# Two-layer hybrid trunk: conv, FFN, spatial gating, top-two mixture of experts

A Trainium2 kernel in raw Bass, and a series of changes to it. Each change is traced through the code, then its result is given.

The kernel streams weight units by DMA from `sp` into a seven-slot `ring`. `act` copies each half of a `split` unit into `w_hi`, `dve` subtracts that from the ring into `w_lo`, and `pe` multiplies with both; `landed`, `hi_ready`, `lo_ready` and `half_used` carry the hand-over. In the mixture-of-experts stage `pe`, `act` and `dve` loop over `items` (the experts plus overflow items): `choose` on `dve` builds one-hot columns, `pick` on `pe` gathers tokens into PSUM, `modulate_item` on `act` writes `xe32`, and `modulate_extra` and `split_item` on `dve` prepare the operands of the next item. An item may carry up to 32 extra rows, for which `pe` also reads the ring slot directly. Buffers of successive stages share one 80 KiB arena, and every order between engines comes from explicit semaphore counts.

## The inputs

The reference program's inputs, by name, type and shape:

~~~text
x: float32 [1, 256, 1024]
c: float32 [1, 1024]
positions: int32 [1, 256]
ada_w: float32 [2, 1024, 6144]
ada_b: float32 [2, 6144]
ln_g: float32 [2, 2, 1024]
ln_b: float32 [2, 2, 1024]
conv_w_in: float32 [1, 1024, 2048]
conv_dw: float32 [1, 31, 1024]
conv_dw_b: float32 [1, 1024]
conv_ln_g: float32 [1, 1024]
conv_ln_b: float32 [1, 1024]
conv_w_out: float32 [1, 1024, 1024]
sgu_w_in: float32 [1, 1024, 4096]
sgu_b_in: float32 [1, 4096]
sgu_ln_g: float32 [1, 2048]
sgu_ln_b: float32 [1, 2048]
sgu_w_s: float32 [1, 8, 128, 128]
sgu_b_s: float32 [1, 8, 128]
sgu_w_out: float32 [1, 2048, 1024]
gdn_w_in: float32 [0, 1024, 4112]
gdn_conv: float32 [0, 4, 3072]
gdn_a_log: float32 [0, 8]
gdn_dt_bias: float32 [0, 8]
gdn_norm_g: float32 [0, 128]
gdn_w_out: float32 [0, 1024, 1024]
mla_w_in: float32 [0, 1024, 832]
mla_q_norm_g: float32 [0, 512]
mla_kv_norm_g: float32 [0, 256]
mla_w_uq: float32 [0, 512, 1536]
mla_w_ukv: float32 [0, 256, 2048]
mla_w_out: float32 [0, 1024, 1024]
ffn_w_in: float32 [1, 1024, 7168]
ffn_w_out: float32 [1, 3584, 1024]
moe_router: float32 [1, 1024, 8]
moe_w_in: float32 [1, 8, 1024, 7168]
moe_w_out: float32 [1, 8, 3584, 1024]
~~~

## The kernel

This version passes the check below. Parts that the changes do not touch are left out, as marked.

~~~python
from contextlib import ExitStack
import concourse.bass as bass
from concourse import mybir
ALU = mybir.AluOpType
ACT = mybir.ActivationFunctionType
F32 = mybir.dt.float32
F32R = mybir.dt.float32r
I32 = mybir.dt.int32
U32 = mybir.dt.uint32
P = 128
BANK = 512
SLOTS = 7
UNIT = 2048
HALF = UNIT // 2
def hybrid_trunk(nc, x, c, ada_w, ada_b, ln_g, ln_b, conv_w_in, conv_dw, conv_dw_b, conv_ln_g,
                 conv_ln_b, conv_w_out, sgu_w_in, sgu_b_in, sgu_ln_g, sgu_ln_b, sgu_w_s, sgu_b_s,
                 sgu_w_out, ffn_w_in, ffn_w_out, moe_router, moe_w_in, moe_w_out, out):
    _, S, D = x.shape
    NT = S // P
    KC = D // P
    F = ffn_w_out.shape[1]
    NJ = F // BANK
    FC = F // P
    E = moe_router.shape[2]
    TAPS = conv_dw.shape[1]
    PADL = TAPS - 1
    HS = sgu_w_out.shape[1]
    HC = HS // P
    G = sgu_w_s.shape[1]
    GW = HS // G
    DEPTH = ada_w.shape[0]
    ALPHA = (2 * DEPTH) ** 0.25
    SEG = 6
    ADB = SEG * D // BANK
    XS = 32
    CAP = P + XS
    NCOL = E + 4
    INU = 4 * NJ
    OUTU = FC // 2
    FFU = INU + OUTU
    DVE_CH = 5
    DIAGS = (KC - DVE_CH) * TAPS
    assert S <= 2 * CAP and E * CAP >= S and 4 * (CAP + 1) > 2 * S
    assert NT == 2 and KC == 8 and FC % 4 == 0 and FFU % SLOTS == 0 and SEG * D // P == 48
    def in_unit(w, col, kh):
        return w.rearrange("(k p) n -> p k n", p=P)[:, 4 * kh:4 * kh + 4, col:col + BANK]
    def out_unit(w, m):
        return w.rearrange("(k p) n -> p k n", p=P)[:, 2 * m:2 * m + 2, :]
    units, ada_at, split_at = [], [], []
    def add_ada(layer, b):
        for kh in range(2):
            ada_at.append(len(units))
            units.append(("ada", len(ada_at) - 1, in_unit(ada_w[layer], b * BANK, kh)))
    def add_split(ap):
        split_at.append(len(units))
        units.append(("split", len(split_at) - 1, ap))
# ... lines 57 to 64 left out
    CONV_OUT = len(split_at)
    for m in range(KC // 2):
        add_split(out_unit(conv_w_out[0], m))
    FFN = len(split_at)
# ... lines 69 to 75 left out
    SGU = len(split_at)
# ... lines 77 to 79 left out
    SGU_OUT = len(split_at)
    for m in range(HC // 2):
        add_split(out_unit(sgu_w_out[0], m))
    MOE = len(split_at)
    MOE_AT = len(units)
    assert MOE_AT % SLOTS == 0 and MOE % 2 == 0
    with ExitStack() as ctx:
        def sem(name):
            return ctx.enter_context(nc.semaphore(name))
        def sb(name, shape, dt=F32):
            return ctx.enter_context(nc.sbuf_tensor(name, shape, dt))
# ... lines 91 to 118 left out
        ps = ctx.enter_context(nc.psum_tensor("ps", [P, 8, BANK], F32))
        ARENA = 80
        sb("arena", [P, ARENA * 256])
        base = nc.sbuf_base - ARENA * 1024
        def at(kib, name, shape, dt=F32):
            return nc.alloc_sbuf_tensor_at(name, shape, dt, offset=int(base + kib * 1024))
# ... lines 125 to 148 left out
        hid_lo = at(52, "hid_lo", [P, FC, S], F32R)
        vv = at(24, "vv", [P, NT, HS])
        uu = at(40, "uu", [P, NT, HS])
        s_lng = at(56, "s_lng", [P, HS])
        s_lnb = at(64, "s_lnb", [P, HS])
        brow = at(72, "brow", [P, 2, BANK])
        uT_hi = at(0, "uT_hi", [P, HC, S], F32R)
        uT_lo = at(56, "uT_lo", [P, HC, S], F32R)
        acc = at(0, "acc", [P, NT, D])
        oneh = at(22, "oneh", [P, NT, CAP])
        ggate = at(9, "ggate", [P, NT, P])
        ggT = at(10, "ggT", [P, 2 * NT, P])
        xe32 = at(24, "xe32", [P, KC, P])
        xe_hi = at(28, "xe_hi", [P, KC, P], F32R)
        xe_lo = at(32, "xe_lo", [P, KC, P], F32R)
        eh_hi = at(36, "eh_hi", [P, FC, P], F32R)
        eh_lo = at(50, "eh_lo", [P, FC, P], F32R)
        ye = at(64, "ye", [P, D])
        e_sil = at(68, "e_sil", [P, 1, BANK])
        e_hid = at(70, "e_hid", [P, 1, BANK])
        hidx_T = at(16, "hidx_T", [P, FC, XS])
        xx = at(20, "xx", [P, KC, XS])
        ggx = at(21, "ggx", [P, NT, P])
        yex = at(72, "yex", [P, D])
        silx = at(76, "silx", [P, P])
        hidx = at(76.5, "hidx", [P, P])
        iotax = at(77.5, "iotax", [P, P])
        small_at = [12 * 1024]
        def small(name, cols, dt=F32):
            t = nc.alloc_sbuf_tensor_at(name, [P, *cols], dt, offset=base + small_at[0])
            n = 4
            for d in cols:
                n *= d
            small_at[0] += (n + 31) // 32 * 32
            assert small_at[0] <= 16 * 1024
            return t
# ... lines 185 to 203 left out
        XF = 8
        meta = small("meta", [XF + 1 + NCOL])
        metai = small("metai", [XF + 1 + NCOL], I32)
        landed = [sem(f"landed{i}") for i in range(SLOTS)]
        x_landed, vec_landed, misc_landed = sem("x_landed"), sem("vec_landed"), sem("misc_landed")
        rows_landed, gb_landed = sem("rows_landed"), sem("gb_landed")
        sln_landed = sem("sln_landed")
        brow_landed = [sem("brow_landed0"), sem("brow_landed1")]
        stored = sem("stored")
        lo_seen = sem("lo_seen")
        consts, pool_step, ws_masked = sem("consts"), sem("pool_step"), sem("ws_masked")
        hi_ready, lo_ready, half_used = sem("hi_ready"), sem("lo_ready"), sem("half_used")
        ada_used, ada_copied, ada_sums, ada_out = sem("ada_used"), sem("ada_copied"), sem("ada_sums"), sem("ada_out")
        vec_ps, vec_out, ws_ps, ws_out = sem("vec_ps"), sem("vec_out"), sem("ws_ps"), sem("ws_out")
        csil_ready, modb_ready, iota_ready = sem("csil_ready"), sem("modb_ready"), sem("iota_ready")
        pad_zero = sem("pad_zero")
        xT_ps, h32_out, h_ready = sem("xT_ps"), sem("h32_out"), sem("h_ready")
        sig_out, glu_out, diag_ready, diag_used = sem("sig_out"), sem("glu_out"), sem("diag_ready"), sem("diag_used")
        taps_out, dconv_out = sem("taps_out"), sem("dconv_out")
# ... lines 223 to 231 left out
        logit_ps, mdif, mgate, mask_ready, rank_ps, meta_ready = (
            sem(n) for n in ("logit_ps", "mdif", "mgate", "mask_ready", "rank_ps", "meta_ready"))
        pick_ready, picked_ps, xe32_out, xe_ready = (
            sem(n) for n in ("pick_ready", "picked_ps", "xe32_out", "xe_ready"))
        ggT_ps, ggT_out, ye_ready, spread_ps, acc_out = (
            sem(n) for n in ("ggT_ps", "ggT_out", "ye_ready", "spread_ps", "acc_out"))
        dve_step, dve_turn, dve_last = sem("dve_step"), sem("dve_turn"), sem("dve_last")
        SB = ((6, 7), (4, 5))
        XB = (4, 2)
        PB = (0, 2, 3)
        YB = (6, 0)
        def flat(t):
            return t.rearrange("p a b -> p (a b)")
        def tok(t):
            return slice(t * P, (t + 1) * P)
        def wait_landed(eng, pos):
            eng.wait_ge(landed[pos % SLOTS], 16 * (pos // SLOTS + 1))
        block = ctx.enter_context(nc.Block())
        @block.sync
        def _(sp):
            for r0, n, vec in ((0, 48, ada_b[0]), (48, 48, ada_b[1]), (96, 8, c[0]), (104, 8, conv_dw_b[0]),
                               (112, 8, conv_ln_g[0]), (120, 8, conv_ln_b[0])):
                sp.dma_start(vecs[r0:r0 + n, :], vec.rearrange("(j p) -> j p", p=P)).then_inc(vec_landed, 16)
            sp.dma_start(vecs2[0:24, :], ln_g.rearrange("l n (j p) -> (l n j) p", p=P)[0:24, :]).then_inc(vec_landed, 16)
            sp.dma_start(vecs2[24:48, :], ln_b.rearrange("l n (j p) -> (l n j) p", p=P)[0:24, :]).then_inc(vec_landed, 16)
            for pos, (kind, n, src) in enumerate(units):
                if pos >= SLOTS:
                    k0, n0, _ = units[pos - SLOTS]
                    if k0 == "ada":
                        sp.wait_ge(ada_used, n0 + 1)
                    else:
                        sp.wait_ge(lo_ready, 2 * n0 + 2)
                dst = ring[:, pos % SLOTS, :].rearrange("p (k n) -> p k n", k=src.shape[1])
                sp.dma_start(dst, src).then_inc(landed[pos % SLOTS], 16)
                if pos == 1:
                    sp.dma_start(xs[:, :, :], x[0].rearrange("(t p) d -> p t d", p=P)).then_inc(x_landed, 16)
            w_in = moe_w_in[0].rearrange("e (k p) n -> e p k n", p=P)
            w_out = moe_w_out[0].rearrange("e (k p) n -> e p k n", p=P)
            def expert(e, i, wholly):
                for u in range(FFU):
                    h = 2 * (MOE + u - SLOTS) + 2
                    if wholly is None:
                        sp.wait_ge(half_used, i * (2 * FFU) + h)
                    else:
                        sp.wait_ge(lo_ready, i * (2 * FFU) + h)
                        sp.sem_inc(lo_seen, 1)
                        sp.wait_ge(half_used, (i * (2 * FFU) + wholly[u >= SLOTS]) + (h - 4))
                    if u < INU:
                        j, part, kh = u // 4, (u % 4) // 2, u % 2
                        src = w_in[bass.ds(e, 1), :, 4 * kh:4 * kh + 4, part * F + j * BANK:part * F + (j + 1) * BANK]
                    else:
                        src = w_out[bass.ds(e, 1), :, 2 * (u - INU):2 * (u - INU) + 2, :]
                    k = src.shape[2]
                    src = src.rearrange("e p k n -> (e p) k n")
                    dst = ring[:, u % SLOTS, :].rearrange("p (k n) -> p k n", k=k)
                    sp.dma_start(dst, src).then_inc(landed[u % SLOTS], 16)
            def freed(i):
                return [sp.value_load(metai[0:1, bass.ds(i + (XF + v), 1)], min_val=0, max_val=1) * 4
                        for v in range(2)]
            expert(0, 0, None)
            sp.wait_ge(meta_ready, 1)
            with sp.Fori(1, E) as i:
                expert(i, i, freed(i))
            items = sp.value_load(metai[0:1, 4:5], min_val=E, max_val=NCOL - 1)
            with sp.If(items > E):
                with sp.Fori(E, items) as i:
                    e = sp.value_load(metai[0:1, bass.ds(i - E, 1)], min_val=0, max_val=E - 1)
                    expert(e, i, freed(i))
                sp.nop()
            for t in range(NT):
                sp.wait_ge(x_ready, 2 * 3 + t + 1)
                sp.dma_start(out[0, tok(t), :], xs[:, t, :]).then_inc(stored, 16)
            sp.wait_ge(stored, 16 * NT)
        @block.gpsimd
        def _(pool):
            pool.memset(ident[:, :], 0.0).then_inc(pool_step, 1)
            pool.memset(ones[:, :], 1.0).then_inc(pool_step, 1)
            pool.memset(tri[:, :], 0.0).then_inc(pool_step, 1)
            pool.memset(sel4[:, :], 0.0).then_inc(pool_step, 1)
            pool.iota(iota_i[:, :], pattern=[[1, P]], base=0, channel_multiplier=0).then_inc(pool_step, 1)
            pool.wait_ge(pool_step, 5)
            pool.affine_select(out=ident[:, :], in_=ident[:, :], compare_op=ALU.not_equal, fill=1.0, base=0,
# ... lines 314 to 316 left out
            for row, seg, layer in ((g1row[:, :], 2, 0), (g2row[:, 0, :], 5, 0), (g2row[:, 1, :], 5, 1)):
                pool.dma_start(row, ada_b[layer, seg * D:(seg + 1) * D].partition_broadcast(P)).then_inc(gb_landed, 16)
            pool.dma_start(lng[:, :], ln_g[0, 0].partition_broadcast(P)).then_inc(rows_landed, 16)
            pool.dma_start(lnb[:, :], ln_b[0, 0].partition_broadcast(P)).then_inc(rows_landed, 16)
            pool.wait_ge(misc_landed, 64)
            pool.affine_select(out=wsm[:, :, :], in_=wsr[:, :, :], compare_op=ALU.is_ge, fill=0.0, base=0,
# ... lines 323 to 330 left out
            def norm_rows(q):
                pool.wait_ge(rows_used, q)
                pool.dma_start(lng[:, :], ln_g[q // 2, q % 2].partition_broadcast(P)).then_inc(rows_landed, 16)
                pool.dma_start(lnb[:, :], ln_b[q // 2, q % 2].partition_broadcast(P)).then_inc(rows_landed, 16)
            norm_rows(1)
            pool.dma_start(g1row[:, :], ada_b[1, 2 * D:3 * D].partition_broadcast(P)).then_inc(gb_landed, 16)
# ... lines 337 to 348 left out
        def _(pe):
            def three(o, a_hi, a_lo, b_hi, b_lo, start, stop):
                nc.tensor.matmul(o, a_hi, b_hi, start=start, stop=False)
                nc.tensor.matmul(o, a_hi, b_lo, start=False, stop=False)
                return nc.tensor.matmul(o, a_lo, b_hi, start=False, stop=stop)
# ... lines 354 to 374 left out
            def turn_x(q, t):
                if q:
                    pe.wait_ge(x_ready, 2 * (q - 1) + t + 1)
                for k in range(KC):
                    mm = nc.tensor.transpose(ps[:, XB[t] + k // 4, (k % 4) * P:(k % 4 + 1) * P],
                                             xs[:, t, tok(k)], ident[:, :])
                mm.then_inc(xT_ps, 1)
            def out_unit_rows(h, hb, a_hi, a_lo, kc, nt, first, last, extra=None):
                pe.wait_ge(lo_ready, h + 1)
                for t in range(nt):
                    for dh in range(2):
# ... lines 386 to 388 left out
                if extra is not None:
                    mm = extra_out(extra, hb % 2, kc)
                mm.then_inc(half_used, 1)
            def in_half_rows(hb, a_hi, a_lo, k0, t, bank):
                for kk in range(2):
# ... lines 394 to 445 left out
            def swiglu(h0, c0, nt, a_hi, a_lo, hid, e_hi, e_lo, after, extra=False):
                for u in range(FFU):
                    j, b_part, kh = u // 4, (u % 4) // 2, u % 2
                    if nt == NT and u < 2:
                        if u == 0:
                            first_block(h0, 1)
                    elif nt == NT and u >= FFU - 2:
                        if u == FFU - 2:
                            last_rows(h0 + (2 * FFU - 4), e_hi, e_lo, FC)
                    elif u < INU:
                        if kh == 0:
                            pe.wait_ge(hid_out if b_part else silu_out, c0 + j)
                        for s in range(2):
                            in_unit_rows(h0 + (2 * u + s), (2 * u + s) % 4, a_hi, a_lo, 4 * kh + 2 * s, nt,
                                         2 * b_part, u % SLOTS if extra else None)
                    else:
                        for s in range(2):
                            kc = 2 * (u - INU) + s
                            if kc % 4 == 0:
                                pe.wait_ge(hidT_lo, c0 + (kc // 4 + 1))
                            if u == INU and s == 0:
                                pe.wait_ge(silu_out, c0 + NJ)
                            out_unit_rows(h0 + (2 * u + s), (2 * u + s) % 4, e_hi, e_lo, kc, nt,
                                          kc == 0, kc == FC - 1, u % SLOTS if extra else None)
                    if u % 4 == 1 and 5 <= u <= INU + 1:
                        j = (u - 5) // 4
                        pe.wait_ge(hid_out, c0 + (j + 1))
                        pe.wait_ge(hidT_lo, c0 + j)
                        for t in range(nt):
                            for f in range(4):
                                mm = nc.tensor.transpose(ps[:, 4 + t, f * P:(f + 1) * P], hid[:, t, tok(f)],
                                                         ident[:, :])
                        if nt == 1:
                            mm = nc.tensor.transpose(ps[:, 5, 0:P], hidx[:, :], ident[:, :])
                        mm.then_inc(hidT_ps, 1)
                    after(u)
# ... lines 482 to 509 left out
            for i in range(8):
# ... lines 511 to 513 left out
                for s in range(2):
                    h = 2 * i + s
                    pe.wait_ge(lo_ready, h + 1)
                    for ch in range(4):
                        for kk in range(2):
                            k = 4 * kh + 2 * s + kk
                            w = slice(kk * BANK + ch * P, kk * BANK + (ch + 1) * P)
                            mm = three(ps[:, 4 * part + ch, 0:S], w_hi[:, h % 4, w], w_lo[:, h % 4, w],
                                       hT_hi[:, k, :], hT_lo[:, k, :], k == 0, k == KC - 1)
                    mm.then_inc(half_used, 1)
            pe.wait_ge(glu_out, 2)
            for n in range(4, ADB):
# ... lines 526 to 534 left out
            for n, ch in enumerate(order):
                if n in (0, 5):
                    pe.wait_ge(taps_out, 2 if n == 0 else 5)
                if n == 2:
                    pe.wait_ge(dconv_out, KC - DVE_CH)
# ... lines 540 to 581 left out
            for r in range(2 * NT * 2):
                t, m = r % 2, r // 2
                pe.wait_ge(gated, NT if r else NT)
                if r >= 4:
                    pe.wait_ge(uT_lo_out, r - 3)
# ... lines 587 to 607 left out
            nc.tensor.matmul(ps[:, 7, 0:E], tri[:, :], mask[:, 0, :], start=True, stop=True)
            nc.tensor.matmul(ps[:, 7, E:2 * E], ones[:, :], mask[:, 0, :], start=True, stop=False)
            nc.tensor.matmul(ps[:, 7, E:2 * E], tri[:, :], mask[:, 1, :], start=False, stop=True)
            nc.tensor.matmul(ps[:, 7, 2 * E:3 * E], ones[:, :], mask[:, 0, :], start=True, stop=False)
            nc.tensor.matmul(ps[:, 7, 2 * E:3 * E], ones[:, :], mask[:, 1, :], start=False, stop=True)\
                .then_inc(rank_ps, 1)
            def pick():
                for k in range(KC):
                    for t in range(NT):
                        mm = nc.tensor.matmul(ps[:, PB[k // 3], (k % 3) * CAP:(k % 3 + 1) * CAP],
                                              xs[:, t, tok(k)], oneh[:, t, :], start=(t == 0), stop=(t == NT - 1))
                mm.then_inc(picked_ps, 1)
            def spread(extra):
                for t in range(NT):
                    for dh in range(2):
                        cols = slice(dh * BANK, (dh + 1) * BANK)
                        mm = nc.tensor.matmul(ps[:, SB[t][dh], :], ggT[:, t, :], ye[:, cols], start=True,
                                              stop=not extra)
                        if extra:
                            mm = nc.tensor.matmul(ps[:, SB[t][dh], :], ggT[:, NT + t, :], yex[:, cols],
                                                  start=False, stop=True)
                mm.then_inc(spread_ps, 1)
            def spread_last(flag):
                with pe.If(flag > 0):
                    spread(True)
                with pe.Else():
                    spread(False)
                pe.nop()
# ... lines 636 to 639 left out
            with pe.Fori(0, items) as i:
                was_extra = pe.value_load(metai[0:1, bass.ds(i + XF, 1)], min_val=0, max_val=1)
                is_extra = pe.value_load(metai[0:1, bass.ds(i + (XF + 1), 1)], min_val=0, max_val=1)
                def between(u):
# ... lines 644 to 656 left out
                    if u == INU - 1:
                        pe.wait_ge(ggT_out, i + 1)
                pe.wait_ge(xe_ready, i + 1)
                h0, c0 = i * (2 * FFU) + 2 * MOE, i * NJ + NJ
                with pe.If(is_extra > 0):
# ... lines 662 to 669 left out
        def _(act):
            def split(pos_slot, landed_count, h, hb, first):
                if first:
                    act.wait_ge(landed[pos_slot], landed_count)
                return nc.scalar.activation(w_hi[:, hb, :], ring[:, pos_slot, (hb % 2) * HALF:(hb % 2 + 1) * HALF],
                                            ACT.Copy).then_inc(hi_ready, 1)
            def split_unit(n):
                pos = split_at[n]
                for s in range(2):
                    h = 2 * n + s
                    if h >= 4:
                        act.wait_ge(half_used, h - 3)
                    split(pos % SLOTS, 16 * (pos // SLOTS + 1), h, h % 4, s == 0)
            def ada_copy(n, bank):
                act.wait_ge(ada_used, 2 * n + 2)
                if n:
                    act.wait_ge(ada_sums, n)
                nc.scalar.activation(modrow[:, :], ps[:, bank, :], ACT.Copy).then_inc(ada_copied, 1)
            def modulate(q, gain, shift, tiles=(0, 1)):
                for t in tiles:
                    act.wait_ge(xT_ps, 2 * q + t + 1)
# ... lines 691 to 698 left out
            def deviation(q, t):
                act.wait_ge(var_ready, 2 * q + t + 1)
                nc.scalar.activation(dev[:, t:t + 1], var[:, t:t + 1], ACT.Sqrt).then_inc(dev_ready, 1)
# ... lines 702 to 708 left out
            def swiglu(h0, c0, nt, unit, sil, e_hi, after):
                for u in range(FFU):
                    unit(u)
                    if u % 4 == 3 and u < INU:
                        j = (u - 3) // 4
                        act.wait_ge(half_used, h0 + 2 * (4 * j + 2))
                        act.wait_ge(hid_out, c0 + j)
                        op = nc.scalar.activation(sil[:, 0:nt, :], ps[:, 0:nt, :], ACT.Silu)
                        if nt == 1:
                            op = nc.scalar.activation(silx[:, :], ps[:, 1, 0:P], ACT.Silu)
                        op.then_inc(silu_out, 1)
                    if u % 4 == 3 and 7 <= u <= INU + 3:
                        j = (u - 7) // 4
                        act.wait_ge(hidT_ps, c0 + (j + 1))
                        if nt == 1:
                            nc.scalar.activation(hidx_T[:, 4 * j:4 * j + 4, :],
                                                 ps[:, 5, 0:P].rearrange("p (k n) -> p k n", k=4), ACT.Copy)
                        for t in range(nt):
                            op = nc.scalar.activation(e_hi[:, 4 * j:4 * j + 4, tok(t)],
                                                      ps[:, 4 + t, :].rearrange("p (k n) -> p k n", k=4), ACT.Copy)
                        op.then_inc(hidT_hi, 1)
                    after(u)
# ... lines 731 to 746 left out
            for i in range(2, 8):
                split_unit(i)
                if i % 4 == 3:
                    blk = i // 4
                    act.wait_ge(half_used, 8 * blk + 4)
                    if blk:
                        act.wait_ge(glu_out, 1)
# ... lines 754 to 781 left out
            def ffn_unit(u):
                if u >= 2:
                    split_unit(FFN + u)
            def ada_between(u):
                if u % 2 and 0 <= (u - 3) // 2 < ADB and u >= 3:
                    ada_copy(ADB + (u - 3) // 2, 6)
            swiglu(2 * FFN, 0, NT, ffn_unit, f_sil, hid_hi, ada_between)
            next_stage(1, SGU)
            def gelu(q):
                act.wait_ge(zb_out, q + 1)
                z = vv if q < 4 else uu
                nc.scalar.activation(z[:, :, (q % 4) * BANK:(q % 4 + 1) * BANK],
                                     z[:, :, (q % 4) * BANK:(q % 4 + 1) * BANK], ACT.Gelu).then_inc(gelu_out, 1)
# ... lines 795 to 810 left out
            def moe_unit(i):
                def unit(u):
                    for s in range(2):
                        act.wait_ge(half_used, i * (2 * FFU) + (2 * (MOE + u) + s - 3))
                        split(u % SLOTS, i * (16 * FFU // SLOTS) + 16 * ((MOE_AT + u) // SLOTS + 1), None,
                              (2 * u + s) % 4, s == 0)
                return unit
            deviation(2, 0)
            modulate(3, ab[:, 2, 0, :], ab[:, 2, 1, :], (0,))
            deviation(2, 1)
            modulate(3, ab[:, 2, 0, :], ab[:, 2, 1, :], (1,))
            act.wait_ge(mdif, 1)
            nc.scalar.activation(tgate[:, :, 0:1], tdif[:, :, :], ACT.Sigmoid, scale=-1.0).then_inc(mgate, 1)
            nc.scalar.activation(tgate[:, :, 1:2], tdif[:, :, :], ACT.Sigmoid).then_inc(mgate, 1)
            def modulate_item():
                for k in range(KC):
                    op = nc.scalar.activation(xe32[:, k, :], ps[:, PB[k // 3], (k % 3) * CAP:(k % 3) * CAP + P],
                                              ACT.Identity, bias=ab[:, 2, 1, k:k + 1], scale=ab[:, 2, 0, k:k + 1])
                op.then_inc(xe32_out, 1)
            act.wait_ge(picked_ps, 1)
            modulate_item()
            act.wait_ge(meta_ready, 1)
            items = act.value_load(metai[0:1, 4:5], min_val=E, max_val=NCOL - 1)
            with act.Fori(0, items) as i:
                def between(u):
                    if u == 6:
# ... lines 837 to 839 left out
                    if u == INU + 5:
                        act.wait_ge(picked_ps, i + 2)
                        modulate_item()
                swiglu(i * (2 * FFU) + 2 * MOE, i * NJ + NJ, 1, moe_unit(i), e_sil, eh_hi, between)
# ... lines 844 to 848 left out
        def _(dve):
            steps = [0]
            def link(ins):
                steps[0] += 1
                ins.then_inc(dve_step, 1)
                dve.wait_ge(dve_step, steps[0])
            def split_unit(n):
                for s in range(2):
                    h = 2 * n + s
                    dve.wait_ge(hi_ready, h + 1)
                    if h >= 4:
                        dve.wait_ge(half_used, h - 3)
                    nc.vector.tensor_tensor(w_lo[:, h % 4, :],
                                            ring[:, split_at[n] % SLOTS, s * HALF:(s + 1) * HALF],
                                            w_hi[:, h % 4, :].bitcast(F32), ALU.subtract).then_inc(lo_ready, 1)
            def ada_take(n, bank):
                layer, b = n // ADB, n % ADB
                dve.wait_ge(ada_sums, n + 1)
                if b // 2 in (2, 5):
                    row = g1row[:, :] if b // 2 == 2 else g2row[:, layer, :]
                    row = row[:, (b % 2) * BANK:(b % 2 + 1) * BANK]
                    dve.wait_ge(gb_landed, 64 if layer else 48)
                    op = nc.vector.scalar_tensor_tensor(out=row, in0=ps[:, bank, :], scalar=1.0, in1=row,
                                                        op0=ALU.add, op1=ALU.add)
# ... lines 873 to 877 left out
            def split_h(q, t):
                dve.wait_ge(h32_out, 2 * q + t + 1)
                link(nc.vector.tensor_copy(hT_hi[:, :, tok(t)], h32[:, :, tok(t)]))
                nc.vector.tensor_tensor(hT_lo[:, :, tok(t)], h32[:, :, tok(t)],
                                        hT_hi[:, :, tok(t)].bitcast(F32), ALU.subtract).then_inc(h_ready, 1)
            def merge(q, layer, sh, sc):
                link(nc.vector.tensor_tensor(ab[:, q, 0, :], lncols[:, 0, q, :], mods[:, layer, sc, :], ALU.mult))
                link(nc.vector.tensor_tensor(ab[:, q, 1, :], lncols[:, 1, q, :], mods[:, layer, sc, :], ALU.mult))
                nc.vector.tensor_tensor(ab[:, q, 1, :], ab[:, q, 1, :], mods[:, layer, sh, :], ALU.add)\
                    .then_inc(ab_ready, 1)
            def variance(t, row, width, ready):
# ... lines 889 to 892 left out
                link(nc.vector.bn_aggr(mv[:, t, :], stats[:, t, 0:n, :].rearrange("p a b -> p (a b)")))
                nc.vector.tensor_scalar(var[:, t:t + 1], mv[:, t, 1:2], 1e-5, None, ALU.add).then_inc(ready, 1)
            def standardise(t, row, out_row, ready, count):
                dve.wait_ge(ready, count)
                link(nc.vector.reciprocal(rstd[:, t:t + 1], dev[:, t:t + 1]))
                return nc.vector.tensor_scalar(out_row, row, mv[:, t, 0:1], rstd[:, t:t + 1], ALU.subtract, ALU.mult)
            def residual(q, t, grow):
                if t == 0:
                    dve.wait_ge(y_done, q + 1)
                else:
                    dve.wait_ge(half_used, 2 * (FFN, SGU, MOE)[q])
                ztmp = ztmp_late if q == 2 else ztmp_early
                y = ps[:, YB[t]:YB[t] + 2, :].rearrange("p a b -> p (a b)")
# ... lines 906 to 909 left out
            def next_stage(q, grow, n):
                residual(q, 0, grow)
                split_unit(n)
                standardise(0, xs[:, 0, :], xs[:, 0, :], dev_ready, 2 * q + 1).then_inc(x_ready, 1)
                residual(q, 1, grow)
                split_h(q + 1, 0)
                standardise(1, xs[:, 1, :], xs[:, 1, :], dev_ready, 2 * q + 2).then_inc(x_ready, 1)
                split_unit(n + 1)
                split_h(q + 1, 1)
            def gain_and_bias(q):
                dve.wait_ge(rows_landed, 32 * (q + 1))
                dve.wait_ge(xT_ps, 2 * (q + 1) + 2)
                for t in range(NT):
                    link(nc.vector.tensor_tensor(xs[:, t, :], xs[:, t, :], lng[:, :], ALU.mult))
                    op = nc.vector.tensor_tensor(xs[:, t, :], xs[:, t, :], lnb[:, :], ALU.add)
                op.then_inc(rows_used, 1)
                dve.wait_ge(rows_used, q + 1)
            def swiglu(h0, c0, nt, unit, sil, hid, e_hi, e_lo, after):
                for u in range(FFU):
                    unit(u)
                    if u % 4 == 1 and 5 <= u <= INU + 1:
                        j = (u - 5) // 4
                        dve.wait_ge(half_used, h0 + 2 * (4 * j + 4))
                        dve.wait_ge(silu_out, c0 + (j + 1))
                        dve.wait_ge(hidT_ps, c0 + j)
                        op = nc.vector.tensor_tensor(hid[:, 0:nt, :], ps[:, 2:2 + nt, :], sil[:, 0:nt, :], ALU.mult)
                        if nt == 1:
                            op = nc.vector.tensor_tensor(hidx[:, :], ps[:, 3, 0:P], silx[:, :], ALU.mult)
                        op.then_inc(hid_out, 1)
                    if u % 4 == 3 and 7 <= u <= INU + 3:
                        j = (u - 7) // 4
                        dve.wait_ge(hidT_hi, c0 + (j + 1))
                        for t in range(nt):
                            op = nc.vector.tensor_tensor(e_lo[:, 4 * j:4 * j + 4, tok(t)],
                                                         ps[:, 4 + t, :].rearrange("p (k n) -> p k n", k=4),
                                                         e_hi[:, 4 * j:4 * j + 4, tok(t)].bitcast(F32), ALU.subtract)
                        op.then_inc(hidT_lo, 1)
                    after(u)
# ... lines 948 to 972 left out
            def glu(blk):
                dve.wait_ge(sig_out, blk + 1)
                dve.wait_ge(half_used, 8 * blk + 8)
                nc.vector.tensor_tensor(ypad[:, 4 * blk:4 * blk + 4, PADL:], ps[:, 4:8, 0:S], sig[:, :, :],
                                        ALU.mult).then_inc(glu_out, 1)
# ... lines 978 to 991 left out
            def taps_done(channels):
                dve.wait_ge(dve_step, max(tap_step[ch] for ch in channels))
                nc.vector.memset(cst[:, 3, 0:1], 0.0).then_inc(taps_out, len(channels))
# ... lines 995 to 1045 left out
            def ffn_unit(u):
                if u >= 2:
                    split_unit(FFN + u)
# ... lines 1049 to 1059 left out
            def add_bias(q):
                dve.wait_ge(half_used, 2 * (SGU + 2 * q + 2))
                dve.wait_ge(brow_landed[q % 2], 16 * (q // 2 + 1))
                z = vv if q < 4 else uu
# ... lines 1064 to 1067 left out
            for i in range(2, 18):
# ... lines 1069 to 1073 left out
                if i in (10, 12):
# ... lines 1075 to 1079 left out
                    link(nc.vector.tensor_tensor(vv[:, t, :], vv[:, t, :], s_lng[:, :], ALU.mult))
                    nc.vector.tensor_tensor(vv[:, t, :], vv[:, t, :], s_lnb[:, :], ALU.add).then_inc(v_ready, 1)
            for t in range(NT):
                dve.wait_ge(sv_ps, t + 1)
# ... lines 1084 to 1099 left out
            for t in range(NT):
                residual(2, t, g1row[:, :])
                standardise(t, xs[:, t, :], xs[:, t, :], dev_ready, 4 + t + 1).then_inc(x_ready, 1)
            for a, v in ((over, 0.0), (dest, -1.0), (gcol, 0.0)):
                nc.vector.memset(a[:, :, :], v)
# ... lines 1105 to 1115 left out
            link(op)
            nc.vector.tensor_tensor(tdif[:, :, :], top[:, :, 1:2], top[:, :, 0:1], ALU.subtract).then_inc(mdif, 1)
            for t in range(NT):
                op = nc.vector.max_index(topi[:, t, :], top[:, t, :], lgt[:, t, :])
# ... lines 1120 to 1124 left out
            link(op)
            nc.vector.tensor_tensor(mask[:, :, :], mask1[:, :, :], mask2[:, :, :], ALU.add).then_inc(mask_ready, 1)
            dve.wait_ge(mgate, 2)
            for t in range(NT):
# ... lines 1129 to 1135 left out
            for t in range(NT):
                op = nc.vector.scalar_tensor_tensor(out=rank1[:, t, :], in0=ps[:, 7, t * E:(t + 1) * E], scalar=1.0,
                                                    in1=mask[:, t, :], op0=ALU.add, op1=ALU.mult)
            link(op)
            nc.vector.tensor_scalar(dest[:, :, 0:E], rank1[:, :, :], 1.0, None, ALU.subtract)
            link(nc.vector.tensor_copy(gcol[:, :, 0:E], gate[:, :, :]))
            def choose(item):
                for t in range(NT):
                    d = dest[:, t, item]
                    nc.vector.tensor_scalar(oneh[:, t, 0:P], iota[:, :], d, None, ALU.is_equal)
                    op = nc.vector.tensor_scalar(ggate[:, t, :], iota[:, :], d, gcol[:, t, item],
                                                 ALU.is_equal, ALU.mult)
                    nc.vector.tensor_scalar(oneh[:, t, P:CAP], iotax[:, 0:XS], d, None, ALU.is_equal)
                    op = nc.vector.tensor_scalar(ggx[:, t, :], iotax[:, :], d, gcol[:, t, item],
                                                 ALU.is_equal, ALU.mult)
                op.then_inc(pick_ready, 1)
            def modulate_extra(step, n):
                dve.wait_ge(xe32_out, n)
                gain, shift = (ab[:, 2, v, :].unsqueeze(2).broadcast_to([P, KC, XS]) for v in range(2))
                for b in range(3):
                    k = slice(3 * b, min(3 * b + 3, KC))
                    picked = ps[:, PB[b], 0:(k.stop - k.start) * CAP].rearrange("p (k n) -> p k n", n=CAP)
                    op = nc.vector.tensor_tensor(xx[:, k, :], picked[:, :, P:CAP], gain[:, k, :], ALU.mult)
                step(op)
                nc.vector.tensor_tensor(xx[:, :, :], xx[:, :, :], shift, ALU.add)
            def split_item(step):
                step(nc.vector.tensor_copy(xe_hi[:, :, :], xe32[:, :, :]))
                nc.vector.tensor_tensor(xe_lo[:, :, :], xe32[:, :, :], xe_hi[:, :, :].bitcast(F32), ALU.subtract)\
                    .then_inc(xe_ready, 1)
            def take_rows():
                for g in range(4):
                    q, cols = slice(32 * g, 32 * g + 32), slice(g * (D // 4), (g + 1) * (D // 4))
                    nc.vector.tensor_tensor(yex[q, cols], ps[q, 1, 0:D // 4], g2row[q, 1, cols], ALU.mult)
                nc.vector.tensor_tensor(ye[:, :], ps[:, 6:8, :].rearrange("p a b -> p (a b)"), g2row[:, 1, :],
                                        ALU.mult).then_inc(ye_ready, 1)
            def add_rows():
                for t in range(NT):
                    for dh in range(2):
                        a = acc[:, t, dh * BANK:(dh + 1) * BANK]
                        op = nc.vector.tensor_tensor(a, ps[:, SB[t][dh], :], a, ALU.add)
                op.then_inc(acc_out, 1)
# ... lines 1177 to 1186 left out
                op = nc.vector.scalar_tensor_tensor(out=oh[:, m, :], in0=before[:, :], scalar=float(m),
                                                    in1=over[:, 0, E:], op0=ALU.is_equal, op1=ALU.mult)
            link(op)
            for m in range(3):
                op = nc.vector.tensor_tensor_reduce(junk[:, 5 * m, :], oh[:, m, :], iota[:, 0:E], 1.0, 0.0, ALU.mult,
                                                    ALU.add, meta[:, m:m + 1])
            link(op)
            nc.vector.tensor_copy(metai[:, :], meta[:, :]).then_inc(meta_ready, 1)
            modulate_extra(link, 1)
            split_item(link)
            for m in range(3):
                for t in range(NT):
                    nc.vector.tensor_tensor_reduce(junk[:, 5 * m + 1 + 2 * t, :], oh[:, m, :], excess[:, t, :], 1.0,
                                                   -1.0, ALU.mult, ALU.add, dest[:, t, E + m:E + m + 1])
                    op = nc.vector.tensor_tensor_reduce(junk[:, 5 * m + 2 + 2 * t, :], oh[:, m, :], gate[:, t, :], 1.0,
                                                        0.0, ALU.mult, ALU.add, gcol[:, t, E + m:E + m + 1])
            link(op)
            dve.wait_ge(rows_landed, 96)
            for step_op in range(3):
                for t in range(NT):
                    a = acc[:, t, :]
                    if step_op == 0:
                        op = nc.vector.tensor_tensor(a, xs[:, t, :], lng[:, :], ALU.mult)
                    elif step_op == 1:
                        op = nc.vector.tensor_tensor(a, a, lnb[:, :], ALU.add)
                    else:
                        op = nc.vector.tensor_scalar(a, a, ALPHA, None, ALU.mult)
                link(op)
                if step_op == 1:
                    dve.sem_inc(rows_used, 1)
            dve.wait_ge(meta_ready, 1)
            items = dve.value_load(metai[0:1, 4:5], min_val=E, max_val=NCOL - 1)
            TURN = 2
            with dve.Fori(0, items) as i:
                turn = [0]
                def step(ins):
                    turn[0] += 1
                    ins.then_inc(dve_turn, 1)
                    dve.wait_ge(dve_turn, i * TURN + turn[0])
                def unit(u):
                    for s in range(2):
                        hb = (2 * u + s) % 4
                        dve.wait_ge(hi_ready, i * (2 * FFU) + (2 * (MOE + u) + s + 1))
                        dve.wait_ge(half_used, i * (2 * FFU) + (2 * (MOE + u) + s - 3))
                        nc.vector.tensor_tensor(w_lo[:, hb, :], ring[:, u % SLOTS, s * HALF:(s + 1) * HALF],
                                                w_hi[:, hb, :].bitcast(F32), ALU.subtract).then_inc(lo_ready, 1)
                def between(u):
                    if u == 0:
                        dve.wait_ge(half_used, i * (2 * FFU) + 2 * MOE)
                        take_rows()
                    if u == 3:
                        dve.wait_ge(spread_ps, i + 1)
                        add_rows()
                    if u == INU - 1:
                        dve.wait_ge(ggT_ps, i + 1)
                        choose(bass.ds(i + 1, 1))
                    if u == INU + 5:
                        modulate_extra(step, i + 2)
                        split_item(step)
                swiglu(i * (2 * FFU) + 2 * MOE, i * NJ + NJ, 1, unit, e_sil, e_hid, eh_hi, eh_lo, between)
                assert turn[0] == TURN
            dve.wait_ge(half_used, items * (2 * FFU) + 2 * MOE)
            take_rows()
            dve.wait_ge(spread_ps, items + 1)
            add_rows()
            dve.wait_ge(acc_out, items + 1)
            for t in range(NT):
                variance(t, acc[:, t, :], D, var_ready)
            dve.wait_ge(rows_landed, 128)
            for t in range(NT):
                link(standardise(t, acc[:, t, :], xs[:, t, :], dev_ready, 6 + t + 1))
                link(nc.vector.tensor_tensor(xs[:, t, :], xs[:, t, :], lng[:, :], ALU.mult))
                nc.vector.tensor_tensor(xs[:, t, :], xs[:, t, :], lnb[:, :], ALU.add).then_inc(x_ready, 1)
_INS = ["x", "c", "ada_w", "ada_b", "ln_g", "ln_b", "conv_w_in", "conv_dw", "conv_dw_b", "conv_ln_g", "conv_ln_b",
        "conv_w_out", "sgu_w_in", "sgu_b_in", "sgu_ln_g", "sgu_ln_b", "sgu_w_s", "sgu_b_s", "sgu_w_out",
        "ffn_w_in", "ffn_w_out", "moe_router", "moe_w_in", "moe_w_out"]
def kernel(**inputs):
# ... lines 1264 to 1269 left out
    for name in _INS:
        a = _np.ascontiguousarray(inputs[name])
        arrays[f"in_{name}"] = a
        args.append(nc.dram_tensor(f"in_{name}", a.shape, _mybir.dt.from_np(a.dtype), kind="ExternalInput").ap())
    shape = inputs["x"].shape
    out = nc.dram_tensor("out_x", shape, _mybir.dt.float32, kind="ExternalOutput").ap()
# ... lines 1276 to 1279 left out
~~~

## The check

Each version is built for the chip and then run in the instruction-level simulator with its race detector on. The run must end, and the outputs must be finite and agree with the reference within bounds. A version can fail by a data race (a PSUM bank conflict among them), a semaphore race, a deadlock, NaN or inf, wrong values, a read of memory that it has not written, or a refusal by the build. The simulator fills memory that was never written with NaN and refuses most reads of bytes that still belong to an earlier tile.

## Change 1, to the kernel above

~~~diff
--- before.py
+++ after.py
@@ -210,7 +210,6 @@
         sln_landed = sem("sln_landed")
         brow_landed = [sem("brow_landed0"), sem("brow_landed1")]
         stored = sem("stored")
-        lo_seen = sem("lo_seen")
         consts, pool_step, ws_masked = sem("consts"), sem("pool_step"), sem("ws_masked")
         hi_ready, lo_ready, half_used = sem("hi_ready"), sem("lo_ready"), sem("half_used")
         ada_used, ada_copied, ada_sums, ada_out = sem("ada_used"), sem("ada_copied"), sem("ada_sums"), sem("ada_out")
@@ -273,9 +272,9 @@
                     if wholly is None:
                         sp.wait_ge(half_used, i * (2 * FFU) + h)
                     else:
+                        used = sp.snap(i * (2 * FFU) + wholly[u >= SLOTS] + (h - 4))
                         sp.wait_ge(lo_ready, i * (2 * FFU) + h)
-                        sp.sem_inc(lo_seen, 1)
-                        sp.wait_ge(half_used, (i * (2 * FFU) + wholly[u >= SLOTS]) + (h - 4))
+                        sp.wait_ge(half_used, used)
                     if u < INU:
                         j, part, kh = u // 4, (u % 4) // 2, u % 2
                         src = w_in[bass.ds(e, 1), :, 4 * kh:4 * kh + 4, part * F + j * BANK:part * F + (j + 1) * BANK]
@@ -1193,6 +1192,7 @@
             link(op)
             nc.vector.tensor_copy(metai[:, :], meta[:, :]).then_inc(meta_ready, 1)
             modulate_extra(link, 1)
+            dve.wait_ge(xe32_out, 1)
             split_item(link)
             for m in range(3):
                 for t in range(NT):
@@ -1242,6 +1242,7 @@
                         choose(bass.ds(i + 1, 1))
                     if u == INU + 5:
                         modulate_extra(step, i + 2)
+                        dve.wait_ge(xe32_out, i + 2)
                         split_item(step)
                 swiglu(i * (2 * FFU) + 2 * MOE, i * NJ + NJ, 1, unit, e_sil, e_hid, eh_hi, eh_lo, between)
                 assert turn[0] == TURN
~~~

The change drops `lo_seen` and its increment, snaps the `half_used` threshold before the `lo_ready` wait in `expert`, and adds a wait on `xe32_out` before each `split_item`. Two things are to be checked: whether both waits on `sp` hold before the `dma_start` that refills a `ring` slot, and whether `modulate_item` brings `xe32_out` to each added count without itself depending on the waiting `dve`.

In the `else` branch `sp` meets `used = sp.snap(...)`, `sp.wait_ge(lo_ready, i * (2 * FFU) + h)`, `sp.wait_ge(half_used, used)` and then `sp.dma_start(dst, src)`. With `SLOTS = 7`, `h` counts both halves of unit u - 7. `unit` on `dve` raises `lo_ready` after reading a ring half, and first waits on `hi_ready` from `split`, so that count covers both splitters. For an extra item, where `pe` reads the slot too, `freed` gives 4 and the second threshold is the full `h`. The snapped sum has the same three terms as the old argument. The Trainium skill's DMA page says that semaphore waits happen on the issuing sequencer before dispatch, so both counts hold before the refill.

`modulate_item` raises `xe32_out` once before the loop and once per trip at `u == INU + 5`: 1, then i + 2. Its wait is on `picked_ps`, fed by `choose` at `u == INU - 1`, six units earlier in `dve`'s program. `modulate_extra` begins with `dve.wait_ge(xe32_out, n)` for the same counts, so each added wait is already met when `dve` arrives.

Verdict: it passes the check.

Result: the version passed the check.

## Change 2, on top of change 1

~~~diff
--- before.py
+++ after.py
@@ -155,7 +155,7 @@
         uT_hi = at(0, "uT_hi", [P, HC, S], F32R)
         uT_lo = at(56, "uT_lo", [P, HC, S], F32R)
         acc = at(0, "acc", [P, NT, D])
-        oneh = at(22, "oneh", [P, NT, CAP])
+        oneh = at(8, "oneh", [P, NT, P])
         ggate = at(9, "ggate", [P, NT, P])
         ggT = at(10, "ggT", [P, 2 * NT, P])
         xe32 = at(24, "xe32", [P, KC, P])
@@ -172,6 +172,7 @@
         yex = at(72, "yex", [P, D])
         silx = at(76, "silx", [P, P])
         hidx = at(76.5, "hidx", [P, P])
+        onehx = at(77, "onehx", [P, NT, XS])
         iotax = at(77.5, "iotax", [P, P])
         small_at = [12 * 1024]
         def small(name, cols, dt=F32):
@@ -237,7 +238,6 @@
         dve_step, dve_turn, dve_last = sem("dve_step"), sem("dve_turn"), sem("dve_last")
         SB = ((6, 7), (4, 5))
         XB = (4, 2)
-        PB = (0, 2, 3)
         YB = (6, 0)
         def flat(t):
             return t.rearrange("p a b -> p (a b)")
@@ -266,15 +266,9 @@
                     sp.dma_start(xs[:, :, :], x[0].rearrange("(t p) d -> p t d", p=P)).then_inc(x_landed, 16)
             w_in = moe_w_in[0].rearrange("e (k p) n -> e p k n", p=P)
             w_out = moe_w_out[0].rearrange("e (k p) n -> e p k n", p=P)
-            def expert(e, i, wholly):
+            def expert(e, i):
                 for u in range(FFU):
-                    h = 2 * (MOE + u - SLOTS) + 2
-                    if wholly is None:
-                        sp.wait_ge(half_used, i * (2 * FFU) + h)
-                    else:
-                        used = sp.snap(i * (2 * FFU) + wholly[u >= SLOTS] + (h - 4))
-                        sp.wait_ge(lo_ready, i * (2 * FFU) + h)
-                        sp.wait_ge(half_used, used)
+                    sp.wait_ge(half_used, i * (2 * FFU) + (2 * (MOE + u - SLOTS) + 2))
                     if u < INU:
                         j, part, kh = u // 4, (u % 4) // 2, u % 2
                         src = w_in[bass.ds(e, 1), :, 4 * kh:4 * kh + 4, part * F + j * BANK:part * F + (j + 1) * BANK]
@@ -284,18 +278,14 @@
                     src = src.rearrange("e p k n -> (e p) k n")
                     dst = ring[:, u % SLOTS, :].rearrange("p (k n) -> p k n", k=k)
                     sp.dma_start(dst, src).then_inc(landed[u % SLOTS], 16)
-            def freed(i):
-                return [sp.value_load(metai[0:1, bass.ds(i + (XF + v), 1)], min_val=0, max_val=1) * 4
-                        for v in range(2)]
-            expert(0, 0, None)
+            with sp.Fori(0, E) as i:
+                expert(i, i)
             sp.wait_ge(meta_ready, 1)
-            with sp.Fori(1, E) as i:
-                expert(i, i, freed(i))
             items = sp.value_load(metai[0:1, 4:5], min_val=E, max_val=NCOL - 1)
             with sp.If(items > E):
                 with sp.Fori(E, items) as i:
                     e = sp.value_load(metai[0:1, bass.ds(i - E, 1)], min_val=0, max_val=E - 1)
-                    expert(e, i, freed(i))
+                    expert(e, i)
                 sp.nop()
             for t in range(NT):
                 sp.wait_ge(x_ready, 2 * 3 + t + 1)
@@ -613,8 +603,12 @@
             def pick():
                 for k in range(KC):
                     for t in range(NT):
-                        mm = nc.tensor.matmul(ps[:, PB[k // 3], (k % 3) * CAP:(k % 3 + 1) * CAP],
-                                              xs[:, t, tok(k)], oneh[:, t, :], start=(t == 0), stop=(t == NT - 1))
+                        nc.tensor.matmul(ps[:, 2 * (k // 4), (k % 4) * P:(k % 4 + 1) * P],
+                                         xs[:, t, tok(k)], oneh[:, t, :], start=(t == 0), stop=(t == NT - 1))
+                for k in range(KC):
+                    for t in range(NT):
+                        mm = nc.tensor.matmul(ps[:, 3, k * XS:(k + 1) * XS], xs[:, t, tok(k)], onehx[:, t, :],
+                                              start=(t == 0), stop=(t == NT - 1))
                 mm.then_inc(picked_ps, 1)
             def spread(extra):
                 for t in range(NT):
@@ -823,7 +817,7 @@
             nc.scalar.activation(tgate[:, :, 1:2], tdif[:, :, :], ACT.Sigmoid).then_inc(mgate, 1)
             def modulate_item():
                 for k in range(KC):
-                    op = nc.scalar.activation(xe32[:, k, :], ps[:, PB[k // 3], (k % 3) * CAP:(k % 3) * CAP + P],
+                    op = nc.scalar.activation(xe32[:, k, :], ps[:, 2 * (k // 4), (k % 4) * P:(k % 4 + 1) * P],
                                               ACT.Identity, bias=ab[:, 2, 1, k:k + 1], scale=ab[:, 2, 0, k:k + 1])
                 op.then_inc(xe32_out, 1)
             act.wait_ge(picked_ps, 1)
@@ -1141,21 +1135,18 @@
             def choose(item):
                 for t in range(NT):
                     d = dest[:, t, item]
-                    nc.vector.tensor_scalar(oneh[:, t, 0:P], iota[:, :], d, None, ALU.is_equal)
+                    nc.vector.tensor_scalar(oneh[:, t, :], iota[:, :], d, None, ALU.is_equal)
                     op = nc.vector.tensor_scalar(ggate[:, t, :], iota[:, :], d, gcol[:, t, item],
                                                  ALU.is_equal, ALU.mult)
-                    nc.vector.tensor_scalar(oneh[:, t, P:CAP], iotax[:, 0:XS], d, None, ALU.is_equal)
+                    nc.vector.tensor_scalar(onehx[:, t, :], iotax[:, 0:XS], d, None, ALU.is_equal)
                     op = nc.vector.tensor_scalar(ggx[:, t, :], iotax[:, :], d, gcol[:, t, item],
                                                  ALU.is_equal, ALU.mult)
                 op.then_inc(pick_ready, 1)
             def modulate_extra(step, n):
-                dve.wait_ge(xe32_out, n)
+                dve.wait_ge(picked_ps, n)
                 gain, shift = (ab[:, 2, v, :].unsqueeze(2).broadcast_to([P, KC, XS]) for v in range(2))
-                for b in range(3):
-                    k = slice(3 * b, min(3 * b + 3, KC))
-                    picked = ps[:, PB[b], 0:(k.stop - k.start) * CAP].rearrange("p (k n) -> p k n", n=CAP)
-                    op = nc.vector.tensor_tensor(xx[:, k, :], picked[:, :, P:CAP], gain[:, k, :], ALU.mult)
-                step(op)
+                step(nc.vector.tensor_tensor(xx[:, :, :], ps[:, 3, 0:KC * XS].rearrange("p (k n) -> p k n", k=KC), gain,
+                                             ALU.mult))
                 nc.vector.tensor_tensor(xx[:, :, :], xx[:, :, :], shift, ALU.add)
             def split_item(step):
                 step(nc.vector.tensor_copy(xe_hi[:, :, :], xe32[:, :, :]))
~~~

The change splits the one-hot into `oneh` and `onehx`, gives the extra columns bank 3, makes `modulate_extra` wait on `picked_ps`, and has `expert` wait on `half_used` alone. Two things are to be checked: whether `half_used` alone implies that every reader of a `ring` slot has finished, and whether `oneh` and `onehx` at their new offsets share no bytes with a live buffer.

`split` reads a ring half and raises `hi_ready`; `unit` on `dve` waits for that, reads the same half and raises `lo_ready`. `out_unit_rows` waits for `lo_ready`, multiplies, calls `extra_out` on the slot for an extra item, and only then raises `half_used`. The Trainium skill's TensorE page has matmuls complete in program order. The count for unit u - 7 thus follows all three readers. In the version it starts from, `expert(0, 0, None)` already refilled all its units, input units included, on this wait alone.

`acc` fills 0 to 8 KiB, `oneh` takes 2 * 128 * 4 = 1 KiB from 8, and `ggate` starts at 9. `hidx` ends at 77, `onehx` takes 256 bytes, and `iotax` starts at 77.5. `uT_hi` also covered 8 KiB and `hid_lo` 77 KiB, but `residual(2, 1)` waits for `half_used` at 2 * `MOE` before `choose`.

`act` now reads banks 0 and 2 and `dve` bank 3, so `picked_ps` suffices for `modulate_extra`. `split_item` still follows a wait on `xe32_out`, and `pe` starts each item behind `xe_ready`.

Verdict: it passes the check.

Result: the version passed the check.

## Change 3, on top of change 2

~~~diff
--- before.py
+++ after.py
@@ -1183,7 +1183,6 @@
             link(op)
             nc.vector.tensor_copy(metai[:, :], meta[:, :]).then_inc(meta_ready, 1)
             modulate_extra(link, 1)
-            dve.wait_ge(xe32_out, 1)
             split_item(link)
             for m in range(3):
                 for t in range(NT):
@@ -1233,7 +1232,6 @@
                         choose(bass.ds(i + 1, 1))
                     if u == INU + 5:
                         modulate_extra(step, i + 2)
-                        dve.wait_ge(xe32_out, i + 2)
                         split_item(step)
                 swiglu(i * (2 * FFU) + 2 * MOE, i * NJ + NJ, 1, unit, e_sil, e_hid, eh_hi, eh_lo, between)
                 assert turn[0] == TURN
~~~

The change removes both `dve` waits on `xe32_out` that stand between `modulate_extra` and `split_item`, before the item loop and inside it. Two things are to be checked: whether `split_item` reads `xe32` only after `modulate_item` on `act` has written it, and whether the next item's matmuls write PSUM banks 0 and 2 only after `modulate_item` has read them.

`modulate_item` on `act` writes `xe32` with eight activations, one per `k`, after its wait on `picked_ps`; the eighth raises `xe32_out`. In the version it starts from, `modulate_extra` on `dve` also waits on `picked_ps`, and runs two `tensor_tensor` over `KC` * `XS` = 256 columns. `split_item` then opens with `nc.vector.tensor_copy(xe_hi[:, :, :], xe32[:, :, :])` over 8 * 128 = 1024 columns.

With both waits gone, one event frees both engines. `picked_ps` reaches 1, `act` begins its eight blocks, and `dve` goes through its two short operations to the copy. No count raised by `act` stands between the wait on `picked_ps` and that copy. It reads `xe32` before `act` has written all of it, while the arena bytes from 24 KiB, where `vv` also starts, still belong to an earlier stage's buffer.

For banks 0 and 2, `xe_ready` no longer carries the reads of `act`, but `pe` also waits for `lo_ready` before the item's first matmul, and that count follows `hi_ready` from a `split` that comes after `modulate_item` on `act`. The copy has no such order, because it is the first instruction of `split_item` and the second raises `xe_ready`. On a chip the copy could take stale values into `xe_hi`.

Verdict: it reads memory that it has not written, or goes out of bounds.

Result: the version read memory that it had not written, or went out of bounds.

~~~text
RuntimeError: Attempt to read data for sbuf tensor xe32_85 (id: 71) accessed memory that's potentially conflicting with
  - ztmp_late_52 (line 124, 
~~~

## Change 4, on top of change 1

~~~diff
--- before.py
+++ after.py
@@ -1192,7 +1192,6 @@
             link(op)
             nc.vector.tensor_copy(metai[:, :], meta[:, :]).then_inc(meta_ready, 1)
             modulate_extra(link, 1)
-            dve.wait_ge(xe32_out, 1)
             split_item(link)
             for m in range(3):
                 for t in range(NT):
~~~

The change removes the `dve` wait for `xe32_out` at 1 before the first `split_item`, and keeps the one inside the item loop. Two things are to be checked: whether the wait inside `modulate_extra(link, 1)` orders the first read of `xe32` after `modulate_item` has written all of it, and whether the loop's count `i + 2` still matches the increments of `xe32_out`.

`modulate_extra` begins with `dve.wait_ge(xe32_out, n)`, and the call before the loop passes n = 1. `modulate_item` writes `xe32[:, k, :]` for k = 0 to 7 and attaches `op.then_inc(xe32_out, 1)` to the eighth activation. The Trainium skill's PSUM page makes the ScalarE queue strict FIFO and lets an increment attached to an engine instruction fire on its completion. Count 1 therefore stands for the whole of `xe32`. `split_item(link)` follows `modulate_extra(link, 1)` on the same `dve` stream, so its first read of `xe32` lies behind that wait. The deleted line asked for the same count a second time.

On `act`, `modulate_item()` runs once after `act.wait_ge(picked_ps, 1)` and once in each trip at `u == INU + 5`. `xe32_out` is therefore 1 on entering the loop and i + 2 after the call in trip i. In trip i `dve` asks for i + 2, in `modulate_extra(step, i + 2)` and in the kept wait. Both loops take their trip count from `metai[0:1, 4:5]`, so increments and waits pair up in every trip.

Verdict: it passes the check.

Result: the version passed the check.

## Change 5, on top of change 4

~~~diff
--- before.py
+++ after.py
@@ -210,6 +210,7 @@
         sln_landed = sem("sln_landed")
         brow_landed = [sem("brow_landed0"), sem("brow_landed1")]
         stored = sem("stored")
+        lo_seen = sem("lo_seen")
         consts, pool_step, ws_masked = sem("consts"), sem("pool_step"), sem("ws_masked")
         hi_ready, lo_ready, half_used = sem("hi_ready"), sem("lo_ready"), sem("half_used")
         ada_used, ada_copied, ada_sums, ada_out = sem("ada_used"), sem("ada_copied"), sem("ada_sums"), sem("ada_out")
@@ -1241,7 +1242,6 @@
                         choose(bass.ds(i + 1, 1))
                     if u == INU + 5:
                         modulate_extra(step, i + 2)
-                        dve.wait_ge(xe32_out, i + 2)
                         split_item(step)
                 swiglu(i * (2 * FFU) + 2 * MOE, i * NJ + NJ, 1, unit, e_sil, e_hid, eh_hi, eh_lo, between)
                 assert turn[0] == TURN
~~~

The change declares the semaphore `lo_seen` again without using it, and removes the `dve` wait for `xe32_out` at `i + 2` before `split_item` in the item loop. Two things are to be checked: whether the unused `lo_seen` leaves the kernel within the semaphores available, and whether the wait in `modulate_extra(step, i + 2)` orders each read of `xe32` in `split_item` after that item's `modulate_item`.

`lo_seen = sem("lo_seen")` enters one more `nc.semaphore`, and the diff adds neither an increment nor a wait on it. The kernel printed above declares the same semaphore beside the same others, so the number of declarations returns to what that kernel already builds with, inside the 256 per NeuronCore that the Trainium skill's architecture overview gives. A semaphore that no engine waits on holds back no engine.

`modulate_extra(step, i + 2)` starts with `dve.wait_ge(xe32_out, n)`, n = i + 2. On `act`, `modulate_item()` raises `xe32_out` once before the loop and once in each trip at `u == INU + 5`, each time on the last of its eight activations. The value i + 2 is therefore reached only by the call in trip i, the one that writes the `xe32` which `split_item(step)` reads next. `split_item(step)` follows `modulate_extra` on the same `dve` stream, so each read of `xe32` lies behind the wait. The reads of banks 0, 2 and 3 in `modulate_extra` come after it too, when `act` has finished with them. The deleted line repeated a count already met.

Verdict: it passes the check.

Result: the version passed the check.
